# A change to a kernel

A Trainium2 kernel in Tile. Each change is traced through the code before it is run; then its result is given, and at the end why.

## The inputs

From the reference program:

~~~python
D_MODEL = 1024
BATCH = 1
SEQ = 256
DEPTH = 2
DEC_BATCH = 1
DEC_SEQ = 2048
PAST_LEN = 512
GRID_W = 64
N_MIXERS = 2
N_CONV_LAYERS = (DEPTH + 1) // 2
N_NA_LAYERS = DEPTH // 2
CONV_WIDTH = D_MODEL
CONV_K = 31
N_HEADS = 16
HEAD_DIM = D_MODEL // N_HEADS
NA_WIDTH = N_HEADS * HEAD_DIM
NA_ROW_WIN = 8
NA_COL_WIN = 16
Q_BLOCK = 128
EPS = 1e-6
NEG_INF = -1e30
kernel_name = 'hybrid_conv_natten_prefix_dit_step'
_drawn_inputs = setup_inputs
def setup_inputs(seed: int = 0) -> dict:
    key = jax.random.key(seed)
    ks = jax.random.split(key, 20)
    f32 = jnp.float32
    nrm = lambda k, shape, s: jax.random.normal(k, shape, f32) * s
    return {
        'x_prompt': nrm(ks[0], (BATCH, SEQ, D_MODEL), 1.0),
        'x_sample': nrm(ks[1], (DEC_BATCH, DEC_SEQ, D_MODEL), 1.0),
        'c': nrm(ks[2], (DEC_BATCH, D_MODEL), 1.0),
        'cache_k': nrm(ks[3], (DEC_BATCH, N_NA_LAYERS, PAST_LEN, N_HEADS, HEAD_DIM), 1.0),
        'cache_v': nrm(ks[4], (DEC_BATCH, N_NA_LAYERS, PAST_LEN, N_HEADS, HEAD_DIM), 1.0),
        'c_ctx': nrm(ks[5], (D_MODEL,), 1.0),
        'norm_g': 1.0 + nrm(ks[6], (DEPTH, D_MODEL), 0.02),
        'ada_w': nrm(ks[7], (DEPTH, D_MODEL, 3 * D_MODEL), 0.5 * D_MODEL ** -0.5),
        'ada_b': nrm(ks[8], (DEPTH, 3 * D_MODEL), 0.02),
        'conv_w_in': nrm(ks[9], (N_CONV_LAYERS, D_MODEL, 3 * CONV_WIDTH), D_MODEL ** -0.5),
        'conv_dw_w': nrm(ks[10], (N_CONV_LAYERS, CONV_K, CONV_WIDTH), CONV_K ** -0.5),
        'conv_dw_b': nrm(ks[11], (N_CONV_LAYERS, CONV_WIDTH), 0.02),
        'conv_ln_g': 1.0 + nrm(ks[12], (N_CONV_LAYERS, CONV_WIDTH), 0.02),
        'conv_ln_b': nrm(ks[13], (N_CONV_LAYERS, CONV_WIDTH), 0.02),
        'conv_w_out': nrm(ks[14], (N_CONV_LAYERS, CONV_WIDTH, D_MODEL), CONV_WIDTH ** -0.5),
        'na_w_in': nrm(ks[15], (N_NA_LAYERS, D_MODEL, 4 * NA_WIDTH), D_MODEL ** -0.5),
        'na_rpb': nrm(ks[16], (N_NA_LAYERS, N_HEADS, 2 * NA_ROW_WIN - 1, 2 * NA_COL_WIN - 1), 0.1),
        'na_w_out': nrm(ks[17], (N_NA_LAYERS, NA_WIDTH, D_MODEL), NA_WIDTH ** -0.5),
        'final_g': 1.0 + nrm(ks[18], (D_MODEL,), 0.02),
    }
def setup_inputs(seed=0):
    import zlib
    import numpy as np
    out = dict(_drawn_inputs(seed))
    spreads = {}
    factors = {'cache_k': 5.229,
     'cache_v': 4.376,
     'norm_g': 2.965,
     'conv_dw_b': 8.0,
     'conv_ln_g': 8.0,
     'conv_ln_b': 8.0,
     'na_rpb': 64.0,
     'final_g': 8.202}
    for name, (base, spread) in spreads.items():
        noise = np.random.default_rng([zlib.crc32(name.encode()), seed]).standard_normal(out[name].shape)
        drawn = base * np.exp(spread * noise) if base else spread * noise
        out[name] = __import__('jax').numpy.asarray(drawn.astype(out[name].dtype))
    for name, factor in factors.items():
        out[name] = (out[name] * factor).astype(out[name].dtype)
    return out
~~~

## The kernel

This version passes the check below. Parts that the changes do not touch are left out, as marked.

~~~python
import itertools
from contextlib import ExitStack
import numpy as np
import concourse.bass as bass
import concourse.tile as tile
from concourse import mybir
from concourse._compat import with_exitstack
from concourse.masks import make_identity
F32 = mybir.dt.float32
F32R = mybir.dt.float32r
BF16 = mybir.dt.bfloat16
AF = mybir.ActivationFunctionType
ALU = mybir.AluOpType
AX = mybir.AxisListType
P = 128
D = 1024
NK = D // P
NPR = 256
NSA = 2048
NTOK = NPR + NSA
TAPS = 31
HALF = TAPS // 2
GAP = NPR + HALF
VCOLS = GAP + NSA
EPS = 1e-6
NH = 16
DH = 64
GW = 64
KR = 8
# ... lines 30 to 35 stand in the diff
BIAS_LEN = (BIAS_ROWS - 1) * BIAS_COLS + 48
RPB_PAD = 256
RPB_PITCH = NH * BIAS_ROWS * BIAS_COLS + 2 * RPB_PAD
KEY_ROWS = [(0, 11), (4, 15), (12, 15), (20, 12)]
JFIRST = [0, 1, 3, 4]
JKIND = [0, 1, 1, 2]
JBIAS = [16, 8, 8, 0]
GKIND = [0, 1, 1, 2]
class Kern:
    def __init__(self, ctx, tc, io):
        self.tc, self.nc, self.io = tc, tc.nc, io
        self.ctx = ctx
        self.cp = ctx.enter_context(tc.tile_pool(name="consts", bufs=1))
        self.dr = ctx.enter_context(tc.tile_pool(name="scratch", bufs=1, space=bass.MemoryType.DRAM))
        d = lambda name, shape: self.dr.tile(shape, F32, name=name, tag=name)
        self.zc_d = d("zc_d", [D, NTOK])
        self.vc_d = d("vc_d", [D, VCOLS])
        self.x1_d = d("x1_d", [NTOK, D])
        self.qh_d = d("qh_d", [D, NTOK])
        self.ql_d = d("ql_d", [D, NTOK])
# ... lines 56 to 64 left out
        self.gate_d = d("gate_d", [2, 2, D])
        self.rpb_d = d("rpb_d", [P + 1, RPB_PITCH])
    def round_pool(self, out, src):
        self.nc.gpsimd.tensor_scalar(out=out, in0=src, scalar1=1.0, scalar2=1.0, op0=ALU.mult, op1=ALU.mult)
    def rest_pool(self, lo, src, hi):
        self.nc.gpsimd.tensor_tensor(out=lo, in0=src, in1=hi.bitcast(F32), op=ALU.subtract)
    def rest_dve(self, lo, src, hi):
        self.nc.vector.tensor_tensor(out=lo, in0=src, in1=hi.bitcast(F32), op=ALU.subtract)
    def t4(self, dt, name, shape=None):
        return self.sp.tile(shape or [P, NK, P], dt, tag="t4", name=name)
    def st(self, dt, name, shape):
        return self.sp.tile(shape, dt, tag="st", name=name)
    def slot(self, dt, name, shape, late=True):
        return self.sp.tile(shape, dt, tag="slot", name=name) if late else self.rp.tile(shape, dt, tag="slot", name=name, bufs=3)
    def mm_bank(self, name, tag="mm"):
        return self.ps.tile([P, 512], F32, tag=tag, name=name)
    def tok_rows(self, src, t0, n):
        return (self.io["x_prompt"] if src == "p" else self.io["x_sample"])[0, t0 : t0 + n, :]
    def col(self, src, t0):
        return t0 if src == "p" else NPR + t0
    def constants(self):
        nc, cp, io = self.nc, self.cp, self.io
        self.ident = cp.tile([P, P], F32, tag="ident", name="ident")
# ... lines 88 to 90 left out
        self.mhalf = cp.tile([P, 1], F32, tag="mhalf", name="mhalf")
# ... lines 92 to 94 left out
        for i, (nm, r) in enumerate(names):
            v = io[nm] if nm == "c_ctx" else io[nm][r]
            nc.sync.dma_start(rows[NK * i : NK * i + NK, :], v.rearrange("(k p) -> k p", p=P))
        nc.scalar.activation(rows[0 : 2 * NK, :], rows[0 : 2 * NK, :], AF.Silu)
        pt = self.mm_bank("vec_ps")
        nr = NK * len(names)
        nc.tensor.transpose(pt[:, :nr], rows, self.ident[:nr, :nr])
        self.vecs = cp.tile([P, len(names), NK], F32, tag="vecs", name="vecs")
        nc.vector.tensor_copy(self.vecs.rearrange("p a k -> p (a k)"), pt[:, :nr])
        self.cs = cp.tile([P, NK, 2], F32, tag="cs", name="cs")
        nc.vector.tensor_copy(self.cs, self.vecs[:, 0:2, :].rearrange("p g k -> p k g"))
        self.norm_g = [self.vecs[:, 2, :], self.vecs[:, 3, :]]
        self.dw_b, self.ln_g, self.ln_b = (self.vecs[:, i, :] for i in (4, 5, 6))
        wrow = self.slot(F32, "dw_rows", [TAPS, D])
        nc.sync.dma_start(wrow, io["conv_dw_w"][0])
        self.dw = cp.tile([P, NK, TAPS], F32, tag="dw", name="dw")
        pt = self.mm_bank("dw_ps")
        for k in range(NK):
            nc.tensor.transpose(pt[:, TAPS * k : TAPS * k + TAPS], wrow[:, k * P : k * P + P], self.ident[:TAPS, :TAPS])
        nc.vector.tensor_copy(self.dw.rearrange("p k t -> p (k t)"), pt[:, : NK * TAPS])
# ... lines 115 to 151 stand in the diff
    def rms_scale(self, xt, name):
        nc = self.nc
        junk = self.st(BF16, name + "_sq", [P, D])
        r = self.sm.tile([P, 1], F32, tag="r", name=name + "_r")
        nc.scalar.activation(junk, xt, AF.Square, accum_out=r)
        nc.gpsimd.tensor_scalar(out=r, in0=r, scalar1=1.0 / D, scalar2=EPS, op0=ALU.mult, op1=ALU.add)
        nc.gpsimd.tensor_tensor(out=r, in0=r, in1=self.mhalf, op=ALU.pow)
        return r
    def unit_rms(self, xt, name):
# ... lines 161 to 170 stand in the diff
        for k in range(NK):
            pt = self.mm_bank(f"{name}_t{k}", "tr")
# ... lines 173 to 180 stand in the diff
            yield True
        rest(*before)
    def hblock(self, layer, src, t0, n, late):
        name = f"h{layer}_{src}{t0}"
        if n == 512:
            hi, lo = (self.slot(F32R, f"{name}_{s}", [P, NK, n], late) for s in ("hi", "lo"))
        else:
            if layer and (src == "p" or t0 == 768):
                both = self.xp.tile([P, 2, NK, n], F32R, tag="x", name=f"{name}_hl", bufs=1)
            else:
                both = self.slot(F32R, f"{name}_hl", [P, 2, NK, n], late)
            hi, lo = both[:, 0], both[:, 1]
        return src, t0, n, hi, lo
    def layer0_blocks(self, parts, rest):
        blocks = [self.hblock(0, *part, part[1] in (512, 1024)) for part in parts]
        todo = [(b, s) for b in blocks for s in range(0, b[2], 256)]
        def scaled(b, s):
            src, t0 = b[:2]
            xts = []
            for a in (t0 + s, t0 + s + P):
                xt = self.t4(F32, f"x_{src}{a}", [P, D])
                self.nc.sync.dma_start(xt, self.tok_rows(src, a, P))
                xts.append(self.unit_rms(xt, f"n0_{src}{a}"))
            return xts
        ahead = scaled(*todo[0])
        for i, (b, s) in enumerate(todo):
            xts = ahead
            if i + 1 < len(todo):
                ahead = scaled(*todo[i + 1])
            self.modulated(xts, 0, 0 if b[0] == "p" else 1, b[3], b[4], s, f"m0_{b[0]}{b[1] + s}", rest)
        return blocks
    def weight(self, w, c0, name):
        nc = self.nc
        return self.halves(w[:, c0 : c0 + P].rearrange("(k p) n -> p k n", p=P), [P, NK, P], name)
    def raw(self, src, shape, name):
        t = self.sp.tile(shape, F32, tag="raw", name=name)
        self.nc.sync.dma_start(t, src)
        return t
    def halves(self, src, shape, name):
        raw = self.raw(src, shape, name + "_w")
        hi, lo = self.t4(F32R, name + "_wh", shape), self.t4(F32R, name + "_wl", shape)
        with self.tc.high_priority():
            self.nc.scalar.copy(hi, raw)
            self.rest_pool(lo, raw, hi)
        return hi, lo
    def project(self, out, w, h):
        wh, wl = w
        hh, hl = h
        for k in range(NK):
# ... lines 230 to 328 stand in the diff
        work = lambda t: self.t4(F32, nm + t) if early or wide else self.xp.tile([P, NK, P], F32, tag="ln", name=nm + t, bufs=4)
        bank = lambda t: self.mm_bank(nm + t, "tr") if early else self.pc.tile([P, 512], F32, tag="ln", name=nm + t, bufs=2)
        v = work("_v")
        c = t0 if src == "p" else GAP + t0
        nc.sync.dma_start(v, self.vc_d[:, c : c + P].rearrange("(k p) t -> p k t", p=P))
        c = self.col(src, t0)
        zs = self.zc_d[:, c : c + P].rearrange("(k p) t -> p k t", p=P)
        if wide:
            z = self.raw(zs, [P, NK, P], nm + "_z")
        else:
            z = work("_z")
            nc.sync.dma_start(z, zs)
        def total(x, name):
            t = self.sm.tile([P, P], F32, tag="s", name=f"{nm}_{name}")
            nc.vector.tensor_reduce(out=t, in_=x.rearrange("p k t -> p t k"), axis=AX.X, op=ALU.add)
            return t
        spread = lambda x: x.unsqueeze(1).broadcast_to([P, NK, P])
        yield
        s1 = total(v, "s1")
        yield
        pm = bank("_mu")[:, :P]
        nc.tensor.matmul(pm, self.ones, s1, start=True, stop=True)
# ... lines 351 to 369 left out
        yield
        nc.scalar.activation(z, z, AF.Silu)
        yield
        nc.vector.tensor_tensor(out=v, in0=v, in1=spread(pr), op=ALU.mult)
        yield
        for k in range(NK):
            nc.scalar.activation(v[:, k, :], v[:, k, :], AF.Silu, scale=self.ln_g[:, k : k + 1], bias=self.ln_b[:, k : k + 1])
            if k == 3:
                yield
        yield
        nc.vector.tensor_tensor(out=v, in0=v, in1=z, op=ALU.mult)
        yield
        yh, yl = self.t4(F32R, nm + "_yh"), self.t4(F32R, nm + "_yl")
        self.round_pool(yh, v)
        self.rest_pool(yl, v, yh)
        y.append((yh, yl))
    def conv_norm(self, src, t0, early=False):
        y = []
# ... lines 388 to 403 stand in the diff
        prepare = res is not None
        todo = [(src, t0 + s) for src, t0, n in blocks for s in range(0, n, P)][len(ready) :]
        def prefetch():
            if todo:
                ready.append(self.conv_norm(*todo.pop(0)))
        while len(ready) < 2:
            prefetch()
        for src, t0, n in blocks:
            if prepare:
                b = self.hblock(1, src, t0, n, False)
                res.append(b)
            g = 0 if src == "p" else 1
            for s in range(0, n, 256):
                xts = []
                for u in range(2):
                    a = t0 + s + u * P
                    prefetch()
                    yh, yl = ready.pop(0)
                    xt = self.t4(F32, f"x1_{src}{a}", [P, D])
                    nc.sync.dma_start(xt, self.tok_rows(src, a, P))
                    for h in range(2):
                        cs = slice(h * 512, h * 512 + 512)
                        pm = self.mm_bank(f"co_{src}{a}_{h}")
                        for k in range(NK):
                            nc.tensor.matmul(pm, yh[:, k, :], wh[k][:, cs], start=k == 0, stop=False)
                            nc.tensor.matmul(pm, yh[:, k, :], wl[k][:, cs], start=False, stop=False)
                            nc.tensor.matmul(pm, yl[:, k, :], wh[k][:, cs], start=False, stop=k == NK - 1)
                        o = self.st(F32, f"co_o{src}{a}_{h}", [P, 512])
                        with self.tc.high_priority():
                            nc.vector.tensor_tensor(out=o, in0=pm, in1=self.gate[g][:, cs], op=ALU.mult)
                        nc.vector.tensor_tensor(out=xt[:, cs], in0=xt[:, cs], in1=o, op=ALU.add)
                    c = self.col(src, a)
                    nc.sync.dma_start(self.x1_d[c : c + P, :], xt)
                    if prepare:
                        xts.append(self.unit_rms(xt, f"n1_{src}{a}"))
                    yield
                if prepare:
                    self.modulated(xts, 1, g, b[3], b[4], s, f"m1_{src}{t0 + s}", self.rest_dve)
    def conv_out_pipeline(self, w, blocks, ready, ahead, res):
        nc = self.nc
        wh, wl = w
        tiles = [(b, s) for b in blocks for s in range(0, b[2], P)]
        names = [(b[0], b[1] + s) for b, s in tiles] + list(ahead)
        norms, out, x1, prep = {}, {}, {}, []
        for i, y in enumerate(ready):
            out[i] = [y]
        def norm(i, first=False):
            if first and len(ready) <= i < len(names):
                out[i] = []
                norms[i] = self.norm_stages(*names[i], out[i], wide=True)
            if i in norms:
                next(norms[i], None)
        def quarter(i, h, q, pm):
            yh, yl = out[i][0]
            cs = slice(h * 512, h * 512 + 512)
            for k in range(4 * q, 4 * q + 4):
                nc.tensor.matmul(pm, yh[:, k, :], wh[k][:, cs], start=k == 0, stop=False)
                nc.tensor.matmul(pm, yh[:, k, :], wl[k][:, cs], start=False, stop=False)
            for k in range(4 * q, 4 * q + 4):
                nc.tensor.matmul(pm, yl[:, k, :], wh[k][:, cs], start=False, stop=k == NK - 1)
        def residual(i, h, pm):
            src, a = names[i]
            cs = slice(h * 512, h * 512 + 512)
            o = self.st(F32, f"co_o{src}{a}_{h}", [P, 512])
            nc.vector.tensor_tensor(out=o, in0=pm, in1=self.gate[0 if src == "p" else 1][:, cs], op=ALU.mult)
            nc.vector.tensor_tensor(out=x1[i][:, cs], in0=x1[i][:, cs], in1=o, op=ALU.add)
        def more():
            if prep:
                next(prep[0], None) or prep.pop(0)
        last = None
        for i in range(len(tiles) + 2):
            src, a = names[i]
            run = i < len(tiles)
            if run:
# ... lines 478 to 491 stand in the diff
            norm(t)
            norm(before)
            scale = None
            if last:
                residual(*last)
            norm(t)
            more()
            if run:
                quarter(i, 0, 1, pm)
            norm(t)
            norm(before)
            norm(t)
            if last:
                scale = self.store_x1(i - 1, names[i - 1], x1, tiles, prep, res)
                last = None
            norm(before)
            if run:
                residual(i, 0, pm)
                more()
                pm = self.mm_bank(f"co_{src}{a}_1")
# ... lines 512 to 514 left out
            if run:
                quarter(i, 1, 1, pm)
                last = i, 1, pm
# ... lines 518 to 526 left out
    def store_x1(self, i, name, x1, tiles, prep, res):
        src, a = name
# ... lines 529 to 532 left out
        def scale():
# ... lines 534 to 537 left out
            if i % 2:
                h = res[-1]
                xts = [x1.pop(i - 1), x1.pop(i)]
                prep.append(self.modulated_steps(xts, 1, 0 if src == "p" else 1, h[3], h[4], s - P, f"m1_{src}{a - P}", self.rest_dve))
        return scale
    def layer1_block(self, src, t0, n, res):
# ... lines 544 to 546 left out
        for s in range(0, n, 256):
            xts = []
            for u in range(2):
                a = t0 + s + u * P
                xt = self.xp.tile([P, D], F32, tag="ln", name=f"x1r_{src}{a}", bufs=4)
# ... lines 552 to 557 left out
    def spread_bias(self):
        src = self.io["rpb_pad"]
        n = src.shape[0]
        dst = self.rpb_d.rearrange("q x -> (q x)")
# ... lines 562 to 564 left out
        src = self.rpb_d.rearrange("q x -> (q x)")
        off = RPB_PAD + (h * BIAS_ROWS + KR - 1 - 4) * BIAS_COLS + KC - 1 - 16
        return bass.AP(src.tensor, src.offset + off, [[RPB_PITCH, P], [1, BIAS_LEN]])
    def na_values(self, blocks, then):
        nc, io = self.nc, self.io
        w_in = io["na_w_in"][0]
# ... lines 571 to 581 left out
        ahead = weights(0)
# ... lines 583 to 599 left out
        nc, io = self.nc, self.io
        w_in = io["na_w_in"][0]
        todo = [(ct, part) for ct in range(NK) for part in (1, 0, 3)]
        weight = lambda ct, part: self.weight(w_in, part * D + ct * P, f"ni{blocks[0][0]}{blocks[0][1]}_{ct}_{part}")
        ahead = weight(*todo.pop(0))
        yield
        for ct in range(NK):
# ... lines 607 to 639 left out
        nm = f"v{c}_{src}{t0}"
# ... lines 641 to 718 left out
    def context_keys(self):
        nc, io = self.nc, self.io
        src = io["cache_k"][0, 0].rearrange("(u t) h d -> u t (h d)", t=P)
# ... lines 722 to 726 left out
        for ct in range(NK):
            pt = self.mm_bank(f"ck_t{ct}", "tr")
# ... lines 729 to 735 left out
    def context_values(self):
        nc = self.nc
        src = self.io["cache_v"][0, 0].rearrange("(u t) h d -> u t h d", t=P)
        for u in range(NCTX // P):
            raw = self.xp.tile([P, NH, DH], F32, tag="ln", name=f"cv{u}", bufs=4)
# ... lines 741 to 748 left out
    def gated_weights(self):
        nc = self.nc
        work = lambda name: self.xp.tile([P, D], F32, tag="ln", name=name, bufs=4)
        gate = [self.spread_row(work(f"gate1_{g}"), self.gate_d[1, g]) for g in range(2)]
        for k in range(NK):
            raw = work(f"w2_{k}")
            rows = slice(k * P, k * P + P)
            nc.sync.dma_start(raw, self.io["na_w_out"][0, rows, :])
            for g in range(2):
                for i in range(2):
                    cs = slice(512 * i, 512 * i + 512)
                    t, hi = (self.bp.tile([P, 512], dt, tag="out", name=f"w2_{k}{g}{i}{s}", bufs=4) for dt, s in ((F32, "t"), (F32R, "h")))
                    lo = t.bitcast(F32R)
                    nc.vector.tensor_tensor(out=t, in0=raw[:, cs], in1=gate[g][:, cs], op=ALU.mult)
                    nc.scalar.copy(hi, t)
                    self.rest_dve(lo, t, hi)
                    nc.sync.dma_start(self.w2_d[g, 0, rows, cs], hi.bitcast(F32))
                    nc.sync.dma_start(self.w2_d[g, 1, rows, cs], lo.bitcast(F32))
                    yield
    @staticmethod
    def weave(main, side, n):
        due = 0
        for _ in main:
            due += n
            while due >= 1:
                next(side, None)
                due -= 1
    def phase1(self):
        tc = self.tc
        with ExitStack() as c:
            late = c.enter_context(ExitStack())
            self.rp = late.enter_context(tc.tile_pool(name="rp", bufs=1, side="right"))
            self.sp = Tagged(c.enter_context(tc.tile_pool(name="sp", bufs=1)), {"slot": 4, "t4": 8, "raw": 2, "st": 7})
            self.sm = c.enter_context(tc.tile_pool(name="sm", bufs=3))
# ... lines 783 to 807 stand in the diff
                prep = itertools.chain(out, *(self.layer1_block(*b, B) for b in rest[1:]))
                self.weave(self.na_values(A, lambda: None), prep, 2)
                for _ in itertools.chain(prep, self.layer1_block(*rest[0], B)):
                    pass
                late.close()
                side = itertools.chain(self.context_keys(), self.masked_bias(), self.gated_weights(), self.context_values())
                rest = self.na_rest(B)
                with tc.tile_pool(name="bp", bufs=1, side="right") as self.bp:
                    self.weave(self.na_values(B, lambda: next(rest)), side, 2)
                    self.weave(itertools.islice(rest, 21), side, 3.5)
                    for _ in side:
                        pass
                self.start_attention()
                for _ in rest:
                    pass
    def start_attention(self):
        self.ep = self.ctx.enter_context(self.tc.tile_pool(name="ep", bufs=1, side="right"))
# ... lines 825 to 836 left out
    def phase2(self):
        tc = self.tc
        with ExitStack() as c:
            bufs = {"w2": 4, "ck": 9, "cv": 9, "p": 3, "pt": 2, "st": 6, "y": 14, "x": 2, "row": 1}
            self.sp = Tagged(c.enter_context(tc.tile_pool(name="ap", bufs=1)), bufs)
            self.sm = c.enter_context(tc.tile_pool(name="asm", bufs=6))
            self.ps = c.enter_context(tc.tile_pool(name="aps", bufs=1, space=bass.MemoryType.PSUM))
            self.fg = None
            E = mybir.EngineType
            c.enter_context(tc.manual_schedule(engines={E.PE, E.Activation, E.DVE, E.Pool}))
            self.attention()
    def bank(self, tag, name, bufs, n=512):
        return self.ps.tile([P, n], F32, tag=tag, name=name, bufs=bufs)
    def attention(self):
        heads = self.sequence
        units = [(hd, j) for hd in heads for j in ([0] if hd.G is None else range(4))]
        self.late = {}
        self.chunks = []
# ... lines 855 to 857 left out
        order = {id(hd): i for i, hd in enumerate(heads)}
# ... lines 859 to 906 left out
        nm = f"a{G}_{h}"
# ... lines 908 to 934 left out
        src = self.qh_d[h * DH : h * DH + DH, a : a + n]
# ... lines 936 to 941 left out
        half = slice(DH, P) if odd else slice(0, DH)
# ... lines 943 to 946 left out
        nm = f"pa{hd.h}"
# ... lines 948 to 967 left out
        hd.pt = T("pt", [P, 2, 2, NPR], F32R, nm + "_pt")
# ... lines 969 to 978 left out
        nm = f"sa{G}_{h}_{j}"
# ... lines 980 to 1001 left out
        for part, w in ((0, P), (1, 8 * R)):
# ... lines 1003 to 1011 left out
        pt = hd.pt[j // 2]
        for part, w, t in ts:
# ... lines 1014 to 1021 left out
        pt, v, cv = hd.pt[pair], hd.v, hd.ctx[hd.h][1]
        c0 = JFIRST[2 * pair]
# ... lines 1024 to 1036 left out
        nm = f"{hd.G}_{hd.h}"
        if hd.b == 0:
            grp["of"] = T("st", [P, n], F32, nm + "_of")
        of = grp["of"]
        t = T("st", [P, n], F32, nm + "_t")
        nc.scalar.copy(t[own], o[other, :n])
        add = lambda: nc.vector.tensor_tensor(out=of[own], in0=o[own, :n], in1=t[own], op=ALU.add)
# ... lines 1044 to 1047 left out
        ct = hd.h // 2
# ... lines 1049 to 1095 left out
        base = 0 if G is None else NPR + G * 512
# ... lines 1097 to 1124 left out
    def evacuate(self):
        if self.full is None:
            return
        x, cs, pm, nm = self.full
        self.full = None
        o = self.T("st", [P, 512], F32, nm)
        self.nc.scalar.copy(o, pm)
        self.nc.gpsimd.tensor_tensor(out=x[:, cs], in0=x[:, cs], in1=o, op=ALU.add)
# ... lines 1133 to 1146 left out
        self.pt = {}
class Tagged:
    def __init__(self, pool, bufs):
        self.pool, self.bufs = pool, bufs
    def tile(self, shape, dt, tag, name):
        return self.pool.tile(shape, dt, tag=tag, name=name, bufs=self.bufs[tag])
# ... lines 1153 to 1187 left out
    io = {n[3:]: nc.dram_tensor(n, a.shape, mybir.dt.from_np(a.dtype), kind="ExternalInput").ap() for n, a in arrays.items()}
    for n, shape in _OUTS:
        io[n] = nc.dram_tensor(f"out_{n}", shape, F32, kind="ExternalOutput").ap()
# ... lines 1191 to 1194 left out
~~~

## The check

Each version is built for the chip and then run in the instruction-level simulator with its race detector on. The run must end, and the outputs must be finite and agree with the reference within bounds. A version can fail by a data race, a semaphore race, a deadlock, NaN or inf, wrong values, a read of memory that it has not written, or a refusal by the build. The simulator fills memory that was never written with NaN and refuses most reads of bytes that still belong to an earlier tile. Tile gives a tile its slot at its first write; tiles of one tag take their slots in the order in which the code first writes them, while other ready work may be reordered; a deadlock over slots is found when the kernel is built.

## Change 1, to the kernel above

~~~diff
--- before.py
+++ after.py
@@ -30,6 +30,8 @@
 KC = 16
 NCTX = 512
 POOL_TAPS = 10
+LAST_POOL_TAPS = 14
+TMP = 3
 NEG = -1e30
 BIAS_ROWS = 2 * KR - 1
 BIAS_COLS = 2 * KC - 1
@@ -115,37 +117,35 @@
         self.shift = [cp.tile([P, 2, NK], F32, tag=f"shift{i}", name=f"shift{i}") for i in range(2)]
         self.gs = [cp.tile([P, 2, NK], F32, tag=f"gs{i}", name=f"gs{i}") for i in range(2)]
         self.carry = cp.tile([P, NK, TAPS - 1], F32, tag="carry", name="carry")
-    def ada_chunk(self, i, c):
-        nc = self.nc
-        w = self.slot(F32, f"adaw{i}_{c}", [P, NK, 512])
+    def ada_chunk(self, i, c, late=True):
+        nc = self.nc
+        w = self.slot(F32, f"adaw{i}_{c}", [P, NK, 512], late)
         nc.sync.dma_start(w, self.io["ada_w"][i][:, c * 512 : c * 512 + 512].rearrange("(k p) n -> p k n", p=P))
+        yield
         pm = self.mm_bank(f"ada_ps{i}_{c}")
         for k in range(NK):
             nc.tensor.matmul(pm[:2, :], self.cs[:, k, :], w[:, k, :], start=k == 0, stop=k == NK - 1)
         m = self.st(F32, f"adam{i}_{c}", [2, 512])
         nc.sync.dma_start(m, self.io["ada_b"][i][c * 512 : c * 512 + 512].unsqueeze(0).broadcast_to([2, 512]))
+        yield
         nc.vector.tensor_tensor(out=m, in0=pm[:2, :], in1=m, op=ALU.add)
-        return m
-    def ada_cols(self, i):
-        nc = self.nc
-        for c in range(4):
-            m = self.ada_chunk(i, c)
-            pt = self.mm_bank(f"adat_ps{i}_{c}", "tr")
-            for q in range(4):
-                nc.tensor.transpose(pt[:, 2 * q : 2 * q + 2], m[:, q * P : q * P + P], self.ident[:2, :2])
-            src = pt[:, :8].rearrange("p (q g) -> p g q", g=2)
-            k0 = 4 * (c % 2)
-            if c < 2:
-                nc.vector.tensor_copy(self.shift[i][:, :, k0 : k0 + 4], src)
-            else:
-                for g in range(2):
-                    nc.vector.scalar_tensor_tensor(
-                        out=self.gs[i][:, g, k0 : k0 + 4], in0=src[:, g, :], scalar=1.0,
-                        in1=self.norm_g[i][:, k0 : k0 + 4], op0=ALU.add, op1=ALU.mult)
-    def ada_gate(self, i):
-        for c in range(2):
-            m = self.ada_chunk(i, 4 + c)
-            self.nc.sync.dma_start(self.gate_d[i, :, c * 512 : c * 512 + 512], m)
+        yield
+        if c >= 4:
+            nc.sync.dma_start(self.gate_d[i, :, c * 512 - 2 * D : c * 512 - 2 * D + 512], m)
+            return
+        pt = self.mm_bank(f"adat_ps{i}_{c}", "tr")
+        for q in range(4):
+            nc.tensor.transpose(pt[:, 2 * q : 2 * q + 2], m[:, q * P : q * P + P], self.ident[:2, :2])
+        yield
+        src = pt[:, :8].rearrange("p (q g) -> p g q", g=2)
+        k0 = 4 * (c % 2)
+        if c < 2:
+            nc.vector.tensor_copy(self.shift[i][:, :, k0 : k0 + 4], src)
+        else:
+            for g in range(2):
+                nc.vector.scalar_tensor_tensor(
+                    out=self.gs[i][:, g, k0 : k0 + 4], in0=src[:, g, :], scalar=1.0,
+                    in1=self.norm_g[i][:, k0 : k0 + 4], op0=ALU.add, op1=ALU.mult)
     def spread_row(self, tile, row):
         self.nc.sync.dma_start(tile, row.unsqueeze(0).broadcast_to([P, D]))
         return tile
@@ -161,10 +161,21 @@
         r = self.rms_scale(xt, name)
         self.nc.gpsimd.tensor_scalar(out=xt, in0=xt, scalar1=r, scalar2=1.0, op0=ALU.mult, op1=ALU.mult)
         return xt
+    def unit_rms_steps(self, xt, name):
+        nc = self.nc
+        junk = self.st(BF16, name + "_sq", [P, D])
+        r = self.sm.tile([P, 1], F32, tag="r", name=name + "_r")
+        nc.scalar.activation(junk, xt, AF.Square, accum_out=r)
+        yield
+        nc.gpsimd.tensor_scalar(out=r, in0=r, scalar1=1.0 / D, scalar2=EPS, op0=ALU.mult, op1=ALU.add)
+        nc.gpsimd.tensor_tensor(out=r, in0=r, in1=self.mhalf, op=ALU.pow)
+        yield
+        nc.scalar.activation(xt, xt, AF.Copy, scale=r)
+        yield
     def modulated(self, *args):
         for _ in self.modulated_steps(*args):
             pass
-    def modulated_steps(self, xts, layer, g, hi, lo, c0, name, rest):
+    def modulated_steps(self, xts, layer, g, hi, lo, c0, name, rest, on_act=False):
         nc = self.nc
         n = P * len(xts)
         before = None
@@ -173,8 +184,12 @@
             for i, xt in enumerate(xts):
                 nc.tensor.transpose(pt[:, i * P : i * P + P], xt[:, k * P : k * P + P], self.ident)
             h = self.xp.tile([P, n], F32, tag="h", name=f"{name}_h{k}", bufs=3) if layer else self.st(F32, f"{name}_h{k}", [P, n])
-            nc.scalar.activation(h, pt[:, :n], AF.Identity, scale=self.gs[layer][:, g, k : k + 1], bias=self.shift[layer][:, g, k : k + 1])
-            self.round_pool(hi[:, k, c0 : c0 + n], h)
+            of = dict(scale=self.gs[layer][:, g, k : k + 1], bias=self.shift[layer][:, g, k : k + 1])
+            if on_act:
+                nc.scalar.activation(hi[:, k, c0 : c0 + n], pt[:, :n], AF.Identity, **of)
+            nc.scalar.activation(h, pt[:, :n], AF.Identity, **of)
+            if not on_act:
+                self.round_pool(hi[:, k, c0 : c0 + n], h)
             if before:
                 rest(*before)
             before = lo[:, k, c0 : c0 + n], h, hi[:, k, c0 : c0 + n]
@@ -230,99 +245,172 @@
             self.nc.tensor.matmul(out, wh[:, k, :], hh[:, k, :], start=k == 0, stop=False)
             self.nc.tensor.matmul(out, wh[:, k, :], hl[:, k, :], start=False, stop=False)
             self.nc.tensor.matmul(out, wl[:, k, :], hh[:, k, :], start=False, stop=k == NK - 1)
-    def conv_in(self, chunk, blocks, during=()):
+    def conv_layer(self, A, part_b):
         nc, io = self.nc, self.io
-        during = dict(during)
         w_in = io["conv_w_in"][0]
-        ns = sum(b[2] for b in blocks if b[0] == "s")
-        ncol = HALF + NPR + HALF + ns if chunk == 0 else 2 * HALF + ns + HALF
-        nout = ncol - 2 * HALF
-        v0 = 0 if chunk == 0 else VCOLS - nout
-        cut = (nout // 2 + 1) // 2 * 2
-        todo = [(ct, part) for ct in range(NK) for part in (1, 0, 2)]
-        ready = []
-        def prefetch():
-            if todo:
-                ct, part = todo.pop(0)
-                ready.append(self.weight(w_in, part * D + ct * P, f"ci{chunk}_{ct}_{part}"))
-        prefetch()
-        pend = []
-        for ct in range(NK):
-            if ct in during:
-                during[ct]()
-            u = self.up.tile([P, ncol], F32, tag="u", name=f"u{chunk}_{ct}", bufs=3)
-            pos = {}
+        events = []
+        at = lambda t, f: events.append((t, len(events), f))
+        B = []
+        sizes = [[b[:3] for b in A], part_b]
+        begin, free = [0.0], [0.0, 0.0]
+        for s in range(2 * NK):
+            begin.append(begin[-1] + 0.0102 * 3 * sum(b[2] for b in sizes[s // NK]))
+        def block(chunk, i):
+            return A[i] if chunk == 0 else B[i]
+        for s in range(2 * NK):
+            chunk, ct = divmod(s, NK)
+            blocks = sizes[chunk]
+            nb = len(blocks)
+            ns = sum(b[2] for b in blocks if b[0] == "s")
+            ncol = HALF + NPR + HALF + ns if chunk == 0 else 2 * HALF + ns + HALF
+            nout = ncol - 2 * HALF
+            v0 = 0 if chunk == 0 else VCOLS - nout
+            cut = (nout // 2 + 1) // 2 * 2
+            base = begin[s]
+            step = begin[s + 1] - base
+            pos = []
+            for src, t0, n in blocks:
+                p0 = HALF if src == "p" else 2 * HALF + (NPR + t0 if chunk == 0 else t0 - blocks[0][1])
+                pos.append(p0)
+            st = {}
+            def start(st=st, chunk=chunk, ct=ct, ncol=ncol):
+                u = st["u"] = self.up.tile([P, ncol], F32, tag="u", name=f"u{chunk}_{ct}", bufs=3)
+                if chunk == 0:
+                    nc.gpsimd.memset(u[:, 0:HALF], 0.0)
+                    nc.gpsimd.memset(u[:, HALF + NPR : 2 * HALF + NPR], 0.0)
+                else:
+                    nc.gpsimd.tensor_copy(u[:, 0 : 2 * HALF], self.carry[:, ct, :])
+                    nc.gpsimd.memset(u[:, ncol - HALF :], 0.0)
+            at(base - 1, start)
+            order = [(part, i) for part in (1, 0) for i in range(nb)]
+            if s == NK:
+                order = [(part, i) for i in range(nb) for part in (1, 0)]
+            order += [(2, i) for i in sorted(range(nb), key=lambda i: blocks[i][1] != 0 or blocks[i][0] == "p")]
+            t = base
+            seen = set()
+            for part, i in order:
+                src, t0, n = blocks[i]
+                if part not in seen:
+                    seen.add(part)
+                    nm = f"ci{chunk}_{ct}_{part}"
+                    wsrc = w_in[:, part * D + ct * P : part * D + ct * P + P].rearrange("(k p) n -> p k n", p=P)
+                    def load(st=st, part=part, nm=nm, wsrc=wsrc):
+                        st["raw", part] = self.raw(wsrc, [P, NK, P], nm + "_w")
+                    def hi(st=st, part=part, nm=nm):
+                        st["hi", part] = self.t4(F32R, nm + "_wh")
+                        nc.scalar.copy(st["hi", part], st["raw", part])
+                    def lo(st=st, part=part, nm=nm):
+                        st["lo", part] = self.t4(F32R, nm + "_wl")
+                        self.rest_pool(st["lo", part], st["raw", part], st["hi", part])
+                    at(t - 18, load)
+                    at(t - 9.5, hi)
+                    at(t - 8.4, lo)
+                def product(st=st, chunk=chunk, ct=ct, part=part, i=i, n=n):
+                    pm = st["pm", part, i] = self.mm_bank(f"ci_ps{chunk}_{ct}_{part}_{i}")
+                    self.project(pm[:, :n], (st["hi", part], st["lo", part]), block(chunk, i)[3:])
+                def evacuate(st=st, chunk=chunk, ct=ct, part=part, i=i, n=n, p0=pos[i], src=src, t0=t0):
+                    pm = st["pm", part, i]
+                    dst = st["u"][:, p0 : p0 + n]
+                    if part == 1:
+                        nc.scalar.activation(dst, pm[:, :n], AF.Sigmoid)
+                    elif part == 0:
+                        nc.vector.tensor_tensor(out=dst, in0=pm[:, :n], in1=dst, op=ALU.mult)
+                    else:
+                        z = self.st(F32, f"z{chunk}_{ct}_{i}", [P, n])
+                        nc.scalar.copy(z, pm[:, :n])
+                        c = self.col(src, t0)
+                        nc.sync.dma_start(self.zc_d[ct * P : ct * P + P, c : c + n], z)
+                at(t, product)
+                t += 0.0102 * n
+                at(t + 0.1, evacuate)
+            done = base + 2 * step / 3 + 0.8
             if chunk == 0:
-                nc.gpsimd.memset(u[:, 0:HALF], 0.0)
-                nc.gpsimd.memset(u[:, HALF + NPR : 2 * HALF + NPR], 0.0)
-                for b in blocks:
-                    pos[b[:2]] = HALF if b[0] == "p" else 2 * HALF + NPR + b[1]
-            else:
-                nc.gpsimd.tensor_copy(u[:, 0 : 2 * HALF], self.carry[:, ct, :])
-                nc.gpsimd.memset(u[:, ncol - HALF :], 0.0)
-                for b in blocks:
-                    pos[b[:2]] = 2 * HALF + b[1] - blocks[0][1]
-            for part in (1, 0, 2):
-                prefetch()
-                w = ready.pop(0)
-                for src, t0, n, hi, lo in blocks:
-                    pm = self.mm_bank(f"ci_ps{chunk}_{ct}_{part}_{src}{t0}")
-                    self.project(pm[:, :n], w, (hi, lo))
-                    dst = u[:, pos[src, t0] : pos[src, t0] + n]
-                    with self.tc.high_priority():
-                        if part == 1:
-                            nc.scalar.activation(dst, pm[:, :n], AF.Sigmoid)
-                        elif part == 0:
-                            nc.vector.tensor_tensor(out=dst, in0=pm[:, :n], in1=dst, op=ALU.mult)
-                        else:
-                            z = self.st(F32, f"z{chunk}_{ct}_{src}{t0}", [P, n])
-                            nc.scalar.copy(z, pm[:, :n])
-                            c = self.col(src, t0)
-                            nc.sync.dma_start(self.zc_d[ct * P : ct * P + P, c : c + n], z)
-            if chunk == 0:
-                nc.gpsimd.tensor_copy(self.carry[:, ct, :], u[:, ncol - 2 * HALF :])
-            a0 = self.conv_ops(chunk, ct, u, 0, cut, v0)
-            a1 = self.conv_ops(chunk, ct, u, cut, nout, v0)
-            h = len(a0) // 2
-            self.interleave(pend, a0[:h])
-            self.interleave(a0[h:], a1[:h])
-            pend = a1[h:]
-        self.interleave(pend, [])
-    @staticmethod
-    def interleave(a, b):
-        for i in range(max(len(a), len(b))):
-            for l in (a, b):
-                if i < len(l):
-                    l[i]()
-    def conv_ops(self, chunk, ct, u, c0, c1, v0):
-        nc = self.nc
-        n = c1 - c0
-        nm = f"cv{chunk}_{ct}_{c0}"
-        state = {}
-        def side():
-            acc = self.up.tile([P, n], F32, tag="side", name=nm + "_p", bufs=4)
-            nc.scalar.activation(acc, u[:, c0 : c0 + n], AF.Copy, scale=self.dw[:, ct, 0:1])
-            for t in range(1, POOL_TAPS):
-                tmp = self.up.tile([P, n], F32, tag="tmp", name=f"{nm}_p{t}")
-                nc.scalar.activation(tmp, u[:, c0 + t : c0 + t + n], AF.Copy, scale=self.dw[:, ct, t : t + 1])
-                nc.gpsimd.tensor_tensor(out=acc, in0=acc, in1=tmp, op=ALU.add)
-            state["side"] = acc
-            state["acc"] = self.pc.tile([P, 1024], F32, tag="acc", name=nm)[:, :n]
-        def tap(t):
-            def f():
-                first = t == POOL_TAPS
-                if first:
-                    side()
-                nc.vector.scalar_tensor_tensor(
-                    out=state["acc"], in0=u[:, c0 + t : c0 + t + n], scalar=self.dw[:, ct, t : t + 1],
-                    in1=state["side"] if first else state["acc"], op0=ALU.mult, op1=ALU.add)
-            return f
-        def store():
-            v = self.up.tile([P, n], F32, tag="side", name=nm + "_v", bufs=4)
-            with self.tc.high_priority():
-                nc.scalar.activation(v, state["acc"], AF.Identity, bias=self.dw_b[:, ct : ct + 1])
-            nc.sync.dma_start(self.vc_d[ct * P : ct * P + P, v0 + c0 : v0 + c1], v)
-        return [tap(t) for t in range(POOL_TAPS, TAPS)] + [store]
+                at(done, lambda st=st, ct=ct, ncol=ncol: nc.gpsimd.tensor_copy(self.carry[:, ct, :], st["u"][:, ncol - 2 * HALF :]))
+            last = s == 2 * NK - 1
+            npool = LAST_POOL_TAPS if last else POOL_TAPS
+            d = 0.0024 * cut
+            for half in range(2):
+                c0, c1 = (0, cut) if half == 0 else (cut, nout)
+                n = c1 - c0
+                nm = f"cv{chunk}_{ct}_{half}"
+                key = ("side", half)
+                def first(st=st, key=key, ct=ct, c0=c0, c1=c1, nm=nm):
+                    st[key] = self.up.tile([P, c1 - c0], F32, tag="side", name=nm + "_p", bufs=4)
+                    nc.scalar.activation(st[key], st["u"][:, c0:c1], AF.Copy, scale=self.dw[:, ct, 0:1])
+                side0 = done + half * (npool - 1) * d
+                at(side0 - (0 if half == 0 else 2.5), first)
+                for tap in range(1, npool):
+                    when = side0 + 0.6 + (tap - 1) * d
+                    def scaled(st=st, key=key, ct=ct, c0=c0, c1=c1, nm=nm, tap=tap):
+                        t = st[key, tap] = self.up.tile([P, c1 - c0], F32, tag="tmp", name=f"{nm}_p{tap}", bufs=TMP)
+                        nc.scalar.activation(t, st["u"][:, c0 + tap : c1 + tap], AF.Copy, scale=self.dw[:, ct, tap : tap + 1])
+                    def add(st=st, key=key, tap=tap):
+                        nc.gpsimd.tensor_tensor(out=st[key], in0=st[key], in1=st[key, tap], op=ALU.add)
+                    at(when - 1.5, scaled)
+                    at(when, add)
+                ready = side0 + (npool - 1) * d + 0.8
+                chain = done + (npool - 1) * d + 1 + half * step / 2
+                every = step / (TAPS - POOL_TAPS)
+                if last:
+                    chain = done + half * step / 2
+                    every = 2 * 0.0013 * cut
+                chain = max(chain, free[half])
+                every = min(every, step / (TAPS - POOL_TAPS)) if last else every * 0.96
+                taps = list(range(npool, TAPS))
+                for k, tap in enumerate(taps):
+                    def f(st=st, key=key, ct=ct, c0=c0, c1=c1, half=half, tap=tap, k=k, nm=nm, last=last):
+                        if k == 0:
+                            st["acc", half] = self.pc.tile([P, 1024], F32, tag="acc", name=nm)[:, : c1 - c0]
+                        acc = st["acc", half]
+                        u = st["u"][:, c0 + tap : c1 + tap]
+                        w = self.dw[:, ct, tap : tap + 1]
+                        if k == 0 and last:
+                            nc.vector.tensor_scalar(out=acc, in0=u, scalar1=w, scalar2=None, op0=ALU.mult)
+                            return
+                        nc.vector.scalar_tensor_tensor(out=acc, in0=u, scalar=w, in1=acc if k else st[key], op0=ALU.mult, op1=ALU.add)
+                    at(chain + k * every, f)
+                end = chain + len(taps) * every
+                if last:
+                    end = max(end, ready)
+                    def join(st=st, key=key, half=half):
+                        nc.vector.tensor_tensor(out=st["acc", half], in0=st[key], in1=st["acc", half], op=ALU.add)
+                    at(end, join)
+                def store(st=st, half=half, c0=c0, c1=c1, ct=ct, nm=nm, v0=v0):
+                    v = self.up.tile([P, c1 - c0], F32, tag="side", name=nm + "_v", bufs=4)
+                    nc.scalar.activation(v, st["acc", half], AF.Identity, bias=self.dw_b[:, ct : ct + 1])
+                    nc.sync.dma_start(self.vc_d[ct * P : ct * P + P, v0 + c0 : v0 + c1], v)
+                at(end + 0.3, store)
+                free[half] = end + 0.6
+        for i, (load, rms, first, every, gap) in enumerate(((begin[3], begin[3] + 14, begin[3] + 26, 3.0, 30), (begin[7] + 3, begin[7] + 14, begin[8] - 7.6, 0.95, 7.6))):
+            src, t0, n = part_b[i]
+            for pair in range(2):
+                shift = 0 if i else gap * pair
+                st = {}
+                def fetch(st=st, pair=pair, src=src, t0=t0):
+                    st["x"] = []
+                    for a in (t0 + 256 * pair, t0 + 256 * pair + P):
+                        x = self.t4(F32, f"x_{src}{a}", [P, D])
+                        nc.sync.dma_start(x, self.tok_rows(src, a, P))
+                        st["x"].append(x)
+                at(load + shift + 4 * pair, fetch)
+                for q in range(2):
+                    def norm(st=st, pair=pair, q=q, t0=t0):
+                        if q not in st:
+                            st[q] = self.unit_rms_steps(st["x"][q], f"n0_s{t0}_{pair}{q}")
+                        next(st[q])
+                    for k in range(3):
+                        at(rms + shift + 4 * pair * i + 3 * q + 2.5 * k, norm)
+                def begin_block(st=st, pair=pair, i=i):
+                    if pair == 0:
+                        B.append(self.hblock(0, *part_b[i], i == 0))
+                    b = B[i]
+                    st["gen"] = self.modulated_steps(st["x"], 0, 1, b[3], b[4], 256 * pair, f"m0_{b[0]}{b[1]}_{pair}", self.rest_dve, True)
+                t = first + gap * pair
+                at(t - 0.1, begin_block)
+                for k in range(NK + 1):
+                    at(t + k * every, lambda st=st: next(st["gen"], None))
+        for _, _, f in sorted(events, key=lambda e: e[:2]):
+            f()
     def norm_stages(self, src, t0, y, early=False, wide=False):
         nc = self.nc
         nm = f"ln_{src}{t0}"
@@ -388,16 +476,18 @@
         for _ in self.norm_stages(src, t0, y, early):
             pass
         return y[0]
-    def out_weight(self, w, name):
-        nc = self.nc
-        hi = [self.slot(F32R, f"{name}_h{i}", [P, NK // 2, D]) for i in range(2)]
-        lo = [self.slot(F32R, f"{name}_l{i}", [P, NK // 2, D]) for i in range(2)]
+    def out_weight(self, w, name, res):
+        nc = self.nc
         for k in range(NK):
+            if k % 4 == 0:
+                hi, lo = (self.slot(F32R, f"{name}_{s}{k}", [P, NK // 2, D]) for s in "hl")
             raw = self.raw(w[k * P : k * P + P, :], [P, D], f"{name}_raw{k}")
-            i, q = divmod(k, NK // 2)
-            nc.scalar.copy(hi[i][:, q, :], raw)
-            self.rest_pool(lo[i][:, q, :], raw, hi[i][:, q, :])
-        return [hi[k // 4][:, k % 4, :] for k in range(NK)], [lo[k // 4][:, k % 4, :] for k in range(NK)]
+            yield
+            nc.scalar.copy(hi[:, k % 4, :], raw)
+            self.rest_pool(lo[:, k % 4, :], raw, hi[:, k % 4, :])
+            res[0].append(hi[:, k % 4, :])
+            res[1].append(lo[:, k % 4, :])
+            yield
     def conv_out(self, w, blocks, ready, res=None):
         nc = self.nc
         wh, wl = w
@@ -478,14 +568,16 @@
                 x1[i] = self.xp.tile([P, D], F32, tag="ln", name=f"x1_{src}{a}", bufs=4)
                 nc.sync.dma_start(x1[i], self.tok_rows(src, a, P))
             t, before = i + 2, i + 1
+            norm(t + 1, True)
+            if run:
+                pm = self.mm_bank(f"co_{src}{a}_0")
             if i == 0:
+                quarter(i, 0, 0, pm)
                 norm(t, True)
                 norm(t)
-            norm(t + 1, True)
             norm(t)
             norm(before)
-            if run:
-                pm = self.mm_bank(f"co_{src}{a}_0")
+            if 0 < i < len(tiles):
                 quarter(i, 0, 0, pm)
             norm(t)
             norm(before)
@@ -783,25 +875,26 @@
             self.ps = c.enter_context(tc.tile_pool(name="ps", bufs=2, space=bass.MemoryType.PSUM))
             with tc.tile_pool(name="convp", bufs=2) as self.up, tc.tile_pool(name="acc", bufs=2, space=bass.MemoryType.PSUM) as self.pc:
                 self.constants()
-                self.ada_cols(0)
+                for _ in itertools.chain(*(self.ada_chunk(0, k) for k in range(4))):
+                    pass
                 A = self.layer0_blocks([("p", 0, 256), ("s", 0, 512), ("s", 512, 512)], self.rest_dve)
-                B = []
-                self.conv_in(0, A, {4: lambda: B.extend(self.layer0_blocks([("s", 1024, 512)], self.rest_pool))})
-                with tc.high_priority():
-                    B += self.layer0_blocks([("s", 1536, 512)], self.rest_dve)
-                ready = []
-                self.conv_in(1, B, {7: lambda: ready.extend(self.conv_norm("p", t, True) for t in (0, P))})
-                self.ada_gate(0)
+                E = mybir.EngineType
+                ordered = {E.PE, E.Activation, E.DVE, E.Pool}
+                with tc.manual_schedule(engines=ordered):
+                    self.conv_layer(A, [("s", 1024, 512), ("s", 1536, 512)])
+                chunks = [self.ada_chunk(i, c, j in (1, 2)) for j, (i, c) in enumerate([(0, 4), (0, 5)] + [(1, c) for c in range(6)])]
+                for _ in itertools.chain(*chunks[:2]):
+                    pass
+                ready = [self.conv_norm("p", t, True) for t in (0, P)]
                 self.gate = [self.spread_row(self.t4(F32, f"gate0_{g}", [P, D]), self.gate_d[0, g]) for g in range(2)]
-                self.ada_cols(1)
-                self.ada_gate(1)
+                w = [[], []]
+                for _ in itertools.chain(*chunks[2:], self.out_weight(self.io["conv_w_out"][0], "co", w)):
+                    pass
             with tc.tile_pool(name="extra", bufs=1) as self.xp, tc.tile_pool(name="lnps", bufs=1, space=bass.MemoryType.PSUM) as self.pc:
                 self.spread_bias()
-                w = self.out_weight(self.io["conv_w_out"][0], "co")
                 A, B = [], []
                 rest = [("s", 768, 256), ("s", 1024, 512), ("s", 1536, 512)]
-                E = mybir.EngineType
-                with tc.manual_schedule(engines={E.PE, E.Activation, E.DVE, E.Pool}):
+                with tc.manual_schedule(engines=ordered):
                     ready = self.conv_out_pipeline(w, [("p", 0, 256), ("s", 0, 512), ("s", 512, 256)], ready, [("s", 768), ("s", 896)], A)
                 out = self.conv_out(w, rest, ready)
                 self.weave(self.na_rest(A), out, 0.5)
~~~

### Trace

1. Hunks in order.
- Constants: `LAST_POOL_TAPS = 14`, `TMP = 3`.
- `ada_chunk` becomes a generator with slot choice `late`, and absorbs `ada_cols` and `ada_gate`. It touches tags slot, st, mm, tr, and `gate_d`, `shift`, `gs`.
- New `unit_rms_steps` (st, r). `modulated_steps` gains `on_act`.
- `conv_layer` replaces `conv_in`, `interleave` and `conv_ops`, with a time-sorted event list. It touches u, side, tmp, acc, t4, raw, slot, st, r, mm, tr, `carry`, `vc_d`, `zc_d`.
- `out_weight` becomes a generator filling `res`.
- `conv_out_pipeline`: `norm(t + 1, True)` and the first quarter move earlier.
- `phase1`: `manual_schedule` around `conv_layer`, new order of the ada chunks, norms, gates and output weights.

2. `ada_chunk` indices. For c=4, `c * 512 - 2 * D` is 0; for c=5 it is 512, so all 1024 gate columns are written. c=0..3 fill `shift` and `gs` halves with k0=0,4,0,4. Chunks 0..3 of layer 0 are exhausted before `layer0_blocks`. `chunks[:2]` are (0,4),(0,5), exhausted before `spread_row` reads `gate_d[0]`. The rest fill layer 1 before the pipeline.

3. Event times. Chunk 0 has 256+512+512=1280 columns, so a step is 39.17 and a third 13.06. Chunk 1 has 1024 columns: step 31.33, third 10.44. Each listed engine in the manual block follows the sorted order, so any tile whose slot is freed only by an access that waits behind the tile's first write would be a deadlock. Each tag is counted below.

4. Tag t4, 8 slots. A weight pair lives from t-9.5 to its last product, t+7.83 in chunk 0. The next pair starts at t+3.56, so at most 4 tiles. The x tiles of block 1024: pair 0 from begin[3] to +47 (26+7*3), pair 1 from +34 to +77, so 4 at once. 4+4=8 fits.
Block 1536: x tiles arrive at begin[7]+3 and +7; pair 0 is last transposed at begin[8]-0.95, pair 1 at +6.65. Near begin[8], the pair for ct 7 part 2 has its last product at -5.23, and the next hi, part 0 of s=8, comes at 5.22-9.5=-4.28. Just before, 2+2+4=8; after it 2+2+4=8 again. Part 2 of s=8 starts at 11.4, after part 1's last product at 10.44. It fits exactly.

5. raw, 2 slots: live t-18 to t-8.4, 9.6 long, against spacing 10.44. At s=8 the starts are -18, -12.8 and 2.9, with releases at -8.4 and -3.18. Two at most.

6. Tag slot. `sp`, 4: A's 512 block takes two, block 1024 two. `rp`, 3: the prompt block one, s0 two. Could block 1536 want two `rp` slots too early? Its first write is at begin[8]-7.6. Part 2 sorts s0 first: its product is at -13.06, and the prompt product at -7.83. Both precede -7.6, so slots are free by then.
B[1] is complete at begin[8]+7.6 (ninth `next`), and its first product in the special s=8 order is at +10.44.

7. u, 3 slots. For s in chunk 0, half 1 starts at done+34.4 with 21 taps of 1.79. The last is at done+70.2=base+97.1, while u[s+3] starts at base+116.5 up to s=5 and at base+108.7 for s=6. For s=7 it starts at begin[7]+100.8, still later. For s=8, `free[1]` delays the chain to done+38.7, last tap base+89; u[11] starts at base+93. Closed.

8. PSUM. mm holds the running product and the one evacuated 0.1 after its successor starts: two. acc gets one tile per half, and `chain = max(chain, free[half])` puts the next first tap after the store. mm 2 + tr 2 + acc 4 banks = 8.

9. Side path. side: at most the two halves, an older half and one v; in s=15, half 1 starts at done+13.7, after s=14's half 1 side was consumed at about done+3.5. tmp lives 1.5 with spacing 1.536 or 1.248: two of three. r in block 1536: lives 14–19, 17–22, 18–23, 21–26 past begin[7], three at most, three slots.

10. Reads before writes. `scaled` for tap 1, half 0 runs at done-0.9, which is 0.2 before the last evacuation. Is it reading unwritten u? It reads u[1:641]; the late block sits at 798..1310, and s0 (286..798) was evacuated at base+21.0. In chunk 1 it reads u[1:521], with block 0 at 30..542 evacuated earlier. Tap 2 runs at done+0.64 (chunk 0) or done+0.35 (chunk 1), after everything.
Side sums: half 0's last add is done+12.9, its chain done+14.8; half 1's 26.7 against 34.4. Chunk 1: 10.6 against 12.2 and 21.8 against at least 27.9. For s=15 the join is at or after `ready`, 0.2 plus one d behind the last add.
`carry` is copied at done and read eight steps later. Norm steps end at +22 and +26, before transposes at +26 and +31.6.

11. Taps. Side covers 0..npool-1, the chain npool..30. For s=15, k=0 multiplies alone and `join` adds side. Vector reads at most one PSUM tensor in every form, as the Trainium skill's PSUM page requires; the Pool side stays in SBUF. With `on_act`, ScalarE writes F32R hi from PSUM, as `halves` already writes F32R by ScalarE; lo is h minus hi.

12. Space, bytes: sp 65536+32768+8192+14336=120832; rp 49152; sm about 1632; convp 15720+10240+7680=33640; printed constants about 3524. The sum is 208780 against about 208 KiB. The left-out constant lines could add a few hundred; about 4 KB remain after 2560 of growth.

13. After the loop: ready norms leave 4 t4 tiles and the gates 2. Slot use: (0,5) and (1,0) in `sp`, then four output-weight tiles, the earlier ones released; the other ada chunks use `rp`. `res` receives 8 hi and 8 lo, matching `wh[k]`, `wl[k]`.

14. Pipeline at i=0: norm 3's loads now precede norm 2's. t4 is 6+2=8 and raw 2, the same set as in the old order; `quarter(0,0,0)` reads the ready out[0], whose tiles free slots for yh, yl. Stage counts per tile are unchanged.

15. The riskiest access is the t4 allocation around begin[8], exactly 8 of 8, closed by the last product of part 2 at -5.23 before `at(t - 9.5, hi)` at -4.28. Residual risk is the space margin and the left-out lines. The forecast is that the version passes.

Verdict before the run: it passes the check (chance of passing: 82 in 100).

### Result

The version passed the check.

## Why change 1 passed

A near version produced NaN or inf:

~~~text
NonfiniteError: gate_d_74 has 131072 nan elements, 100%
~~~

From that version to this one (the hunks that bear on the fault; 5 others are left out):

~~~diff
--- before.py
+++ after.py
@@ -413,33 +410,6 @@
                 for k in range(NK + 1):
                     at(t + k * every, lambda st=st: next(st["gen"], None))
-        end = begin[-1]
-        step = lambda g: lambda: next(g, None)
-        for j, (i, c) in enumerate([(0, 4), (0, 5)] + [(1, c) for c in range(6)]):
-            g = self.ada_chunk(i, c, j in (1, 2))
-            at(end + (-100, -80, -60, 0.1, 0.2, 7.2, 28.2, 35.2)[j], step(g))
-            for t in (0, 7.5, 9, 11):
-                at(end + 7 * j + t, step(g))
-        def gates():
-            self.gate = [self.spread_row(self.t4(F32, f"gate0_{g}", [P, D]), self.gate_d[0, g]) for g in range(2)]
-        at(end + 2, gates)
-        w = [[], []]
-        g = self.out_weight(self.io["conv_w_out"][0], "co", w)
-        for k in range(NK):
-            t = end + (W_DUE + 3 * k if k < 4 else W_DUE2 + 3 * k - 12)
-            at(t - 6, step(g))
-            at(t, step(g))
-        ready, norms = [], []
-        for j, t in enumerate((0, P)):
-            ready.append([])
-            g = self.norm_stages("p", t, ready[-1], True)
-            for k in range(18):
-                at(end + LN_DUE + 12 * j + 2.5 * k, step(g))
-        for j, t in enumerate((0, P)):
-            norms.append(([], None))
-            norms[-1] = norms[-1][0], self.norm_stages("s", t, norms[-1][0], wide=True)
-            at(end + LN_DUE + 60 + 3 * j, step(norms[-1][1]))
         for _, _, f in sorted(events, key=lambda e: e[:2]):
             f()
-        return w, ready, norms
     def norm_stages(self, src, t0, y, early=False, wide=False):
         nc = self.nc
@@ -915,5 +882,13 @@
                 ordered = {E.PE, E.Activation, E.DVE, E.Pool}
                 with tc.manual_schedule(engines=ordered):
-                    w, ready, norms = self.conv_layer(A, [("s", 1024, 512), ("s", 1536, 512)])
+                    self.conv_layer(A, [("s", 1024, 512), ("s", 1536, 512)])
+                chunks = [self.ada_chunk(i, c, j in (1, 2)) for j, (i, c) in enumerate([(0, 4), (0, 5)] + [(1, c) for c in range(6)])]
+                for _ in itertools.chain(*chunks[:2]):
+                    pass
+                ready = [self.conv_norm("p", t, True) for t in (0, P)]
+                self.gate = [self.spread_row(self.t4(F32, f"gate0_{g}", [P, D]), self.gate_d[0, g]) for g in range(2)]
+                w = [[], []]
+                for _ in itertools.chain(*chunks[2:], self.out_weight(self.io["conv_w_out"][0], "co", w)):
+                    pass
             with tc.tile_pool(name="extra", bufs=1) as self.xp, tc.tile_pool(name="lnps", bufs=1, space=bass.MemoryType.PSUM) as self.pc:
                 self.spread_bias()
~~~

The easiest place to break is the gate row's path through DRAM. `ada_chunk` is now a generator, and for c >= 4 its store to `gate_d` runs only on the fourth `next`. The passing version exhausts `chunks[:2]`, which are (0,4) and (0,5), before `spread_row` reads `self.gate_d[0, g]`, so both 512-column halves are written first.

The near version scheduled the reader separately: `at(end + 2, gates)`. Chunk (0,4) takes its first step at end-100, then end+0 (matmul and bias load), end+7.5 (add) and end+9 (store). Chunk (0,5) stores at end+16. The events are emitted in time order, so both broadcasts were emitted before either store, and a later store cannot be a dependency of an earlier read. The message reports 131072 NaN elements, 100%, for `gate_d_74`. That is 128 × 1024, the size of one broadcast of an unwritten row, which is what `spread_row` reads. The near version's schedule puts the layer 1 stores to `gate_d` inside `conv_layer` too, before `gated_weights` reads that layer, so the `gate0` broadcast is the read that found nothing written.

Two rules decide it: Tile tracks dependencies from the accesses in the order the code issues them, and never-written memory is NaN.

Inside `conv_layer` the tightest count also holds. The t4 tag reaches 8 of 8 slots near begin[8], and ct 7's part 2 weights see their last product at -5.22, before the next `hi` at -4.28.

The trace in hindsight. The forecast was right. Step 2 decided the risk that the near run exposes: (0,4) and (0,5) are exhausted before `spread_row` reads `gate_d[0]`. Steps 4 to 10 close the hand-timed order inside `conv_layer`. The -5.23 of steps 4 and 15 is -5.22 when recomputed (512 × 0.0102), which changes nothing. The other recounts agree: t4 peaks at 8, the s=8 half 1 chain starts at done+38.7, and the space sum is 208780 bytes. The trace did not count tag st. The pass settles step 12's doubt about the left-out constant lines, and step 14's reliance on the unprinted parts of `norm_stages` and the pipeline, for the build and simulator only. No run on the chip is shown.

To carry over. When straight-line code becomes generators stepped by a timetable, find the step that holds each DRAM store and check that it is emitted before every read of those bytes, including a read placed by its own separate event.
